# Waits of the tensor engine around the column sums of the modulation projection, in the attention scores and after the recurrent branch

A Trainium2 kernel in raw Bass, reviewed for correctness before it was run.

## The reference

~~~python
import math
import jax, jax.numpy as jnp
from jax import lax
import numpy as np
D_MODEL = 1024
BATCH = 1
SEQ = 256
DEPTH = 1
ATTN_HEAD_DIM = 64
ATTN_Q_HEADS = 16
ATTN_KV_HEADS = 2
ATTN_GROUP = ATTN_Q_HEADS // ATTN_KV_HEADS
ATTN_WIDTH = ATTN_Q_HEADS * ATTN_HEAD_DIM
ATTN_KV_WIDTH = ATTN_KV_HEADS * ATTN_HEAD_DIM
WINDOW = 128
ATTN_BLOCK = 128
HGRN_EXPAND = 128
HGRN_HEADS = D_MODEL // HGRN_EXPAND
HGRN_K = HGRN_EXPAND
HGRN_V = D_MODEL // HGRN_HEADS
HGRN_KEY_WIDTH = HGRN_HEADS * HGRN_K
HGRN_WIDTH = HGRN_HEADS * HGRN_V
CHUNK = 64
FFN_HIDDEN = -(-(8 * D_MODEL) // (3 * 256)) * 256
EPS = 1e-6
NEG_INF = -1e30
IN_SPLITS = (ATTN_WIDTH, ATTN_KV_WIDTH, ATTN_KV_WIDTH,
             HGRN_KEY_WIDTH, HGRN_KEY_WIDTH, HGRN_WIDTH, HGRN_WIDTH,
             D_MODEL, D_MODEL)
IN_WIDTH = sum(IN_SPLITS)
def rmsnorm(x, g):
    xf = x.astype(jnp.float32)
    y = xf * lax.rsqrt(jnp.mean(xf * xf, axis=-1, keepdims=True) + EPS)
    return (y * g.astype(jnp.float32)).astype(x.dtype)
def split_columns(p):
    idx = np.cumsum(np.array(IN_SPLITS))[:-1].tolist()
    return jnp.split(p, idx, axis=-1)
def sliding_window_sink_attention(q, k, v, sinks):
    B, S = q.shape[0], q.shape[1]
    nb = S // ATTN_BLOCK
    qb = q.reshape(B, nb, ATTN_BLOCK, ATTN_KV_HEADS, ATTN_GROUP, ATTN_HEAD_DIM)
    kb = k.reshape(B, nb, ATTN_BLOCK, ATTN_KV_HEADS, ATTN_HEAD_DIM)
    vb = v.reshape(B, nb, ATTN_BLOCK, ATTN_KV_HEADS, ATTN_HEAD_DIM)
    def with_prev(t):
        prev = jnp.concatenate([jnp.zeros_like(t[:, :1]), t[:, :-1]], axis=1)
        return jnp.concatenate([prev, t], axis=2)
    kw, vw = with_prev(kb), with_prev(vb)
    scale = 1.0 / math.sqrt(ATTN_HEAD_DIM)
    scores = jnp.einsum('bnqhgd,bnkhd->bnhgqk', qb, kw).astype(jnp.float32) * scale
    qi = jnp.arange(ATTN_BLOCK)[:, None]
    kj = jnp.arange(2 * ATTN_BLOCK)[None, :]
    rel = qi + ATTN_BLOCK - kj
    key_pos = jnp.arange(nb)[:, None, None] * ATTN_BLOCK - ATTN_BLOCK + kj[None]
    valid = (rel >= 0)[None] & (rel < WINDOW)[None] & (key_pos >= 0)
    scores = jnp.where(valid[None, :, None, None], scores, NEG_INF)
    sink = jnp.broadcast_to(
        sinks.astype(jnp.float32).reshape(1, 1, ATTN_KV_HEADS, ATTN_GROUP, 1, 1),
        scores.shape[:-1] + (1,))
    probs = jax.nn.softmax(jnp.concatenate([scores, sink], axis=-1), axis=-1)[..., :-1]
    out = jnp.einsum('bnhgqk,bnkhd->bnqhgd', probs.astype(v.dtype), vw)
    return out.reshape(B, S, ATTN_WIDTH)
def hgrn2_chunkwise(q, k, v, log_f):
    B, S, H, K = q.shape
    V = v.shape[-1]
    n = S // CHUNK
    def to_chunks(t):
        return t.reshape(B, n, CHUNK, H, t.shape[-1]).transpose(1, 0, 3, 2, 4)
    causal = jnp.tril(jnp.ones((CHUNK, CHUNK), dtype=bool))
    def step(state, inp):
        qc, kc, vc, gc = inp
        b = jnp.cumsum(gc, axis=2)
        b_mid = b[:, :, CHUNK // 2 - 1:CHUNK // 2]
        b_last = b[:, :, -1:]
        a = jnp.einsum('bhck,bhsk->bhcs', qc * jnp.exp(b - b_mid), kc * jnp.exp(b_mid - b))
        a = jnp.where(causal, a, 0.0)
        o = (jnp.einsum('bhcs,bhsv->bhcv', a, vc)
             + jnp.einsum('bhck,bhkv->bhcv', qc * jnp.exp(b), state))
        state = (jnp.exp(b_last)[:, :, 0, :, None] * state
                 + jnp.einsum('bhsk,bhsv->bhkv', kc * jnp.exp(b_last - b), vc))
        return state, o
    s0 = jnp.zeros((B, H, K, V), jnp.float32)
    _, o = lax.scan(step, s0, (to_chunks(q), to_chunks(k), to_chunks(v), to_chunks(log_f)))
    return o.transpose(1, 0, 3, 2, 4).reshape(B, S, H, V)
def hgrn2_branch(hq, hf, hi, hg, lb, norm_g):
    B, S = hq.shape[0], hq.shape[1]
    fp = hf.astype(jnp.float32)
    log_f = jnp.log(lb + (1.0 - lb) * jax.nn.sigmoid(fp))
    k = (1.0 - lb) * jax.nn.sigmoid(-fp)
    q = jax.nn.silu(hq.astype(jnp.float32))
    shp_k = (B, S, HGRN_HEADS, HGRN_K)
    o = hgrn2_chunkwise(q.reshape(shp_k), k.reshape(shp_k),
                        hi.astype(jnp.float32).reshape(B, S, HGRN_HEADS, HGRN_V),
                        log_f.reshape(shp_k))
    o = o * lax.rsqrt(jnp.mean(o * o, axis=-1, keepdims=True) + EPS)
    o = o.reshape(B, S, HGRN_WIDTH) * norm_g.astype(jnp.float32)
    o = o * jax.nn.sigmoid(hg.astype(jnp.float32))
    return o.astype(hq.dtype)
def first_inputs(seed: int = 0) -> dict:
    key = jax.random.key(seed)
    ks = jax.random.split(key, 20)
    D, F = D_MODEL, FFN_HIDDEN
    nrm = lambda k, shape, fan_in: jax.random.normal(k, shape, jnp.float32) * fan_in ** -0.5
    gain = lambda k, shape: 1.0 + 0.05 * jax.random.normal(k, shape, jnp.float32)
    return {
        "x": jax.random.normal(ks[0], (BATCH, SEQ, D), jnp.float32),
        "norm_mix_g": gain(ks[1], (DEPTH, D)),
        "w_in": nrm(ks[2], (DEPTH, D, IN_WIDTH), D),
        "b_in": 0.01 * jax.random.normal(ks[3], (DEPTH, IN_WIDTH), jnp.float32),
        "attn_sinks": 0.5 * jax.random.normal(ks[4], (DEPTH, ATTN_Q_HEADS), jnp.float32),
        "hgrn_lb_logits": gain(ks[5], (DEPTH + 1, HGRN_KEY_WIDTH)),
        "hgrn_norm_g": gain(ks[6], (DEPTH, HGRN_WIDTH)),
        "w_branch_attn": nrm(ks[7], (DEPTH, ATTN_WIDTH, D), ATTN_WIDTH),
        "w_branch_hgrn": nrm(ks[8], (DEPTH, HGRN_WIDTH, D), HGRN_WIDTH),
        "w_out": nrm(ks[9], (DEPTH, D, D), D),
        "norm_ffn_g": gain(ks[10], (DEPTH, D)),
        "w_ffn_gate": nrm(ks[11], (DEPTH, D, F), D),
        "w_ffn_up": nrm(ks[12], (DEPTH, D, F), D),
        "w_ffn_down": nrm(ks[13], (DEPTH, F, D), F),
        "norm_final_g": gain(ks[14], (D,)),
    }
def first_block(x, norm_mix_g, w_in, b_in, attn_sinks, hgrn_lb_logits, hgrn_norm_g,
              w_branch_attn, w_branch_hgrn, w_out, norm_ffn_g, w_ffn_gate, w_ffn_up,
              w_ffn_down, norm_final_g):
    lb_all = jnp.cumsum(jax.nn.softmax(hgrn_lb_logits.astype(jnp.float32), axis=0), axis=0)
    h = x
    for layer in range(DEPTH):
        u = rmsnorm(h, norm_mix_g[layer])
        p = jnp.einsum('bsd,de->bse', u, w_in[layer]) + b_in[layer]
        aq, ak, av, hq, hf, hi, hg, gate_a, gate_b = split_columns(p)
        y_attn = sliding_window_sink_attention(aq, ak, av, attn_sinks[layer])
        y_hgrn = hgrn2_branch(hq, hf, hi, hg, lb_all[layer], hgrn_norm_g[layer])
        ya = jnp.einsum('bse,ed->bsd', y_attn, w_branch_attn[layer])
        yb = jnp.einsum('bse,ed->bsd', y_hgrn, w_branch_hgrn[layer])
        merged = jax.nn.sigmoid(gate_a) * ya + jax.nn.sigmoid(gate_b) * yb
        h = h + jnp.einsum('bsd,de->bse', merged, w_out[layer])
        u = rmsnorm(h, norm_ffn_g[layer])
        z = (jax.nn.silu(jnp.einsum('bsd,df->bsf', u, w_ffn_gate[layer]))
             * jnp.einsum('bsd,df->bsf', u, w_ffn_up[layer]))
        h = h + jnp.einsum('bsf,fd->bsd', z, w_ffn_down[layer])
    return rmsnorm(h, norm_final_g)
D_MIX = D_MODEL
SSD_WIDTH = D_MIX // 2
ATTN_WIDTH_2 = D_MIX - SSD_WIDTH
SSD_HEAD_DIM = 64
SSD_HEADS = SSD_WIDTH // SSD_HEAD_DIM
SSD_GROUPS = 2
SSD_HPG = SSD_HEADS // SSD_GROUPS
SSD_STATE = 128
SSD_CONV = 4
SSD_CHUNK = CHUNK
XBC_DIM = SSD_WIDTH + 2 * SSD_GROUPS * SSD_STATE
ATTN_HEADS = ATTN_WIDTH_2 // ATTN_HEAD_DIM
LEFT_CHUNKS = 8
BAND = (LEFT_CHUNKS + 1) * CHUNK
MAX_REL = 128
N_REL = 2 * MAX_REL + 1
FFN_DIM = 2816
FFN_CONV = 3
ADA_DIM = 6 * D_MODEL
IN_SIZES = (SSD_WIDTH, XBC_DIM, SSD_HEADS, ATTN_WIDTH_2, ATTN_WIDTH_2, ATTN_WIDTH_2)
IN_DIM = sum(IN_SIZES)
IN_SPLITS_2 = [int(v) for v in np.cumsum(IN_SIZES)[:-1]]
def rmsnorm_2(x, w):
    xf = x.astype(jnp.float32)
    y = xf * lax.rsqrt(jnp.mean(xf * xf, axis=-1, keepdims=True) + EPS)
    return (y * w.astype(jnp.float32)).astype(x.dtype)
def causal_dwconv(x, w):
    k, ch = w.shape
    return lax.conv_general_dilated(x, w[:, None, :].astype(x.dtype), window_strides=(1,),
                                    padding=[(k - 1, 0)], dimension_numbers=('NWC', 'WIO', 'NWC'),
                                    feature_group_count=ch)
def ssd_scan(xdt, adt, bm, cm):
    b, s = xdt.shape[:2]
    nc = s // SSD_CHUNK
    L = SSD_CHUNK
    X = xdt.reshape(b, nc, L, SSD_GROUPS, SSD_HPG, SSD_HEAD_DIM)
    A = adt.reshape(b, nc, L, SSD_GROUPS, SSD_HPG)
    Bm = bm.reshape(b, nc, L, SSD_GROUPS, SSD_STATE)
    Cm = cm.reshape(b, nc, L, SSD_GROUPS, SSD_STATE)
    a_cs = jnp.cumsum(A, axis=2)
    seg = a_cs[:, :, :, None] - a_cs[:, :, None]
    causal = jnp.tril(jnp.ones((L, L), dtype=bool))[:, :, None, None]
    decay_ls = jnp.exp(jnp.where(causal, seg, -jnp.inf))
    cb = jnp.einsum('bclgn,bcsgn->bclsg', Cm, Bm)
    y_diag = jnp.einsum('bclsg,bclsge,bcsgep->bclgep', cb, decay_ls, X)
    decay_to_end = jnp.exp(a_cs[:, :, -1:] - a_cs)
    states = jnp.einsum('bclgn,bclge,bclgep->bcgepn', Bm, decay_to_end, X)
    chunk_decay = jnp.exp(a_cs[:, :, -1])
    def step(h, inp):
        st, dec = inp
        return h * dec[..., None, None] + st, h
    _, prev = lax.scan(step, jnp.zeros_like(states[:, 0]),
                       (jnp.moveaxis(states, 1, 0), jnp.moveaxis(chunk_decay, 1, 0)))
    prev = jnp.moveaxis(prev, 0, 1)
    y_off = jnp.einsum('bclgn,bcgepn,bclge->bclgep', Cm, prev, jnp.exp(a_cs))
    return (y_diag + y_off).reshape(b, s, SSD_HEADS, SSD_HEAD_DIM)
def ssd_mixer(z, xbc, dt_raw, conv_w, conv_b, dt_bias, a_log, d_skip, norm_w):
    b, s, _ = xbc.shape
    xbc = jax.nn.silu(causal_dwconv(xbc, conv_w) + conv_b.astype(xbc.dtype))
    xs, bm, cm = jnp.split(xbc.astype(jnp.float32), [SSD_WIDTH, SSD_WIDTH + SSD_GROUPS * SSD_STATE], axis=-1)
    xs = xs.reshape(b, s, SSD_HEADS, SSD_HEAD_DIM)
    bm = bm.reshape(b, s, SSD_GROUPS, SSD_STATE)
    cm = cm.reshape(b, s, SSD_GROUPS, SSD_STATE)
    dt = jax.nn.softplus(dt_raw.astype(jnp.float32) + dt_bias.astype(jnp.float32))
    A = -jnp.exp(a_log.astype(jnp.float32))
    y = ssd_scan(xs * dt[..., None], dt * A, bm, cm)
    y = y + d_skip.astype(jnp.float32)[:, None] * xs
    y = y.reshape(b, s, SSD_WIDTH) * jax.nn.silu(z.astype(jnp.float32))
    return rmsnorm_2(y, norm_w).astype(z.dtype)
def chunk_attention(q, k, v, rel_bias):
    b, s, _ = q.shape
    nc = s // CHUNK
    pad = LEFT_CHUNKS * CHUNK
    qc = q.reshape(b, nc, CHUNK, ATTN_HEADS, ATTN_HEAD_DIM)
    def band(t):
        tp = jnp.pad(t.reshape(b, s, ATTN_HEADS, ATTN_HEAD_DIM), ((0, 0), (pad, 0), (0, 0), (0, 0)))
        tp = tp.reshape(b, nc + LEFT_CHUNKS, CHUNK, ATTN_HEADS, ATTN_HEAD_DIM)
        return jnp.concatenate([tp[:, w:w + nc] for w in range(LEFT_CHUNKS + 1)], axis=2)
    kb, vb = band(k), band(v)
    scores = jnp.einsum('bcqhd,bckhd->bhcqk', qc, kb).astype(jnp.float32) * (ATTN_HEAD_DIM ** -0.5)
    qi = jnp.arange(CHUNK)[:, None]
    kj = jnp.arange(BAND)[None, :]
    rel_idx = jnp.clip(qi - kj + pad, -MAX_REL, MAX_REL) + MAX_REL
    bias = rel_bias.astype(jnp.float32)[:, rel_idx]
    key_pos = jnp.arange(nc)[:, None] * CHUNK - pad + kj
    valid = (key_pos >= 0)[:, None, :]
    scores = jnp.where(valid, scores + bias[:, None], jnp.finfo(jnp.float32).min)
    p = jax.nn.softmax(scores, axis=-1).astype(v.dtype)
    o = jnp.einsum('bhcqk,bckhd->bcqhd', p, vb)
    return o.reshape(b, s, ATTN_WIDTH_2)
def conv_ffn(h, w_up, conv_w, w_down):
    u = causal_dwconv(h @ w_up, conv_w)
    g, val = jnp.split(u, 2, axis=-1)
    return (jax.nn.silu(g) * val) @ w_down
def second_inputs(seed: int = 0) -> dict:
    key = jax.random.key(seed)
    ks = jax.random.split(key, 24)
    f32 = jnp.float32
    nrm = lambda k, shape, sc: jax.random.normal(k, shape, f32) * sc
    u = jax.random.uniform(ks[10], (DEPTH, SSD_HEADS), f32)
    dt0 = jnp.exp(u * (jnp.log(0.1) - jnp.log(0.001)) + jnp.log(0.001))
    return {
        "x": nrm(ks[0], (BATCH, SEQ, D_MODEL), 1.0),
        "c": nrm(ks[1], (BATCH, D_MODEL), 1.0),
        "norm_mix_w": 1.0 + nrm(ks[2], (DEPTH, D_MODEL), 0.05),
        "w_ada": nrm(ks[3], (DEPTH, D_MODEL, ADA_DIM), 0.02),
        "b_ada": nrm(ks[4], (DEPTH, ADA_DIM), 0.02),
        "w_in": nrm(ks[5], (DEPTH, D_MODEL, IN_DIM), D_MODEL ** -0.5),
        "ssd_conv_w": nrm(ks[6], (DEPTH, SSD_CONV, XBC_DIM), SSD_CONV ** -0.5),
        "ssd_conv_b": nrm(ks[7], (DEPTH, XBC_DIM), 0.02),
        "dt_bias": dt0 + jnp.log(-jnp.expm1(-dt0)),
        "a_log": jnp.log(jax.random.uniform(ks[8], (DEPTH, SSD_HEADS), f32, 1.0, 16.0)),
        "d_skip": 1.0 + nrm(ks[9], (DEPTH, SSD_HEADS), 0.1),
        "ssd_norm_w": 1.0 + nrm(ks[11], (DEPTH, SSD_WIDTH), 0.05),
        "rel_bias": nrm(ks[12], (DEPTH, ATTN_HEADS, N_REL), 0.5),
        "w_out": nrm(ks[13], (DEPTH, D_MIX, D_MODEL), D_MIX ** -0.5),
        "norm_ffn_w": 1.0 + nrm(ks[14], (DEPTH, D_MODEL), 0.05),
        "w_up": nrm(ks[15], (DEPTH, D_MODEL, 2 * FFN_DIM), D_MODEL ** -0.5),
        "ffn_conv_w": nrm(ks[16], (DEPTH, FFN_CONV, 2 * FFN_DIM), FFN_CONV ** -0.5),
        "w_down": nrm(ks[17], (DEPTH, FFN_DIM, D_MODEL), FFN_DIM ** -0.5),
        "final_norm_w": 1.0 + nrm(ks[18], (D_MODEL,), 0.05),
    }
def second_block(x, c, norm_mix_w, w_ada, b_ada, w_in, ssd_conv_w, ssd_conv_b, dt_bias, a_log, d_skip,
              ssd_norm_w, rel_bias, w_out, norm_ffn_w, w_up, ffn_conv_w, w_down, final_norm_w):
    c_act = jax.nn.silu(c)
    for l in range(DEPTH):
        mod = (c_act @ w_ada[l] + b_ada[l])[:, None, :]
        sh_m, sc_m, g_m, sh_f, sc_f, g_f = jnp.split(mod, 6, axis=-1)
        h = rmsnorm_2(x, norm_mix_w[l]) * (1 + sc_m) + sh_m
        z, xbc, dt_raw, q, k, v = jnp.split(h @ w_in[l], IN_SPLITS_2, axis=-1)
        y_ssd = ssd_mixer(z, xbc, dt_raw, ssd_conv_w[l], ssd_conv_b[l], dt_bias[l], a_log[l],
                          d_skip[l], ssd_norm_w[l])
        y_att = chunk_attention(q, k, v, rel_bias[l])
        x = x + g_m * (jnp.concatenate([y_ssd, y_att], axis=-1) @ w_out[l])
        h = rmsnorm_2(x, norm_ffn_w[l]) * (1 + sc_f) + sh_f
        x = x + g_f * conv_ffn(h, w_up[l], ffn_conv_w[l], w_down[l])
    return rmsnorm_2(x, final_norm_w)
def setup_inputs(seed=0):
    out = dict(first_inputs(seed))
    for name, value in second_inputs(seed + 1).items():
        if name != "x":
            out[name + "_2"] = value
    return out
def reference(
    x, norm_mix_g, w_in, b_in, attn_sinks, hgrn_lb_logits, hgrn_norm_g, w_branch_attn,
    w_branch_hgrn, w_out, norm_ffn_g, w_ffn_gate, w_ffn_up, w_ffn_down, norm_final_g, c_2,
    norm_mix_w_2, w_ada_2, b_ada_2, w_in_2, ssd_conv_w_2, ssd_conv_b_2, dt_bias_2, a_log_2,
    d_skip_2, ssd_norm_w_2, rel_bias_2, w_out_2, norm_ffn_w_2, w_up_2, ffn_conv_w_2, w_down_2,
    final_norm_w_2,
):
    x = first_block(
        x, norm_mix_g, w_in, b_in, attn_sinks, hgrn_lb_logits, hgrn_norm_g, w_branch_attn,
        w_branch_hgrn, w_out, norm_ffn_g, w_ffn_gate, w_ffn_up, w_ffn_down, norm_final_g,
    )
    return second_block(
        x, c_2, norm_mix_w_2, w_ada_2, b_ada_2, w_in_2, ssd_conv_w_2, ssd_conv_b_2, dt_bias_2,
        a_log_2, d_skip_2, ssd_norm_w_2, rel_bias_2, w_out_2, norm_ffn_w_2, w_up_2,
        ffn_conv_w_2, w_down_2, final_norm_w_2,
    )
_drawn_inputs = setup_inputs
def setup_inputs(seed=0):
    import zlib
    import numpy as np
    out = dict(_drawn_inputs(seed))
    spreads = {}
    factors = {'b_in': 5.032,
     'attn_sinks': 8.0,
     'hgrn_lb_logits': 8.0,
     'hgrn_norm_g': 3.268,
     'norm_mix_w_2': 2.731,
     'ssd_conv_b_2': 8.0,
     'ssd_norm_w_2': 3.632,
     'norm_ffn_w_2': 3.052,
     'd_skip_2': 21.665}
    for name, (base, spread) in spreads.items():
        noise = np.random.default_rng([zlib.crc32(name.encode()), seed]).standard_normal(out[name].shape)
        drawn = base * np.exp(spread * noise) if base else spread * noise
        out[name] = __import__('jax').numpy.asarray(drawn.astype(out[name].dtype))
    for name, factor in factors.items():
        out[name] = (out[name] * factor).astype(out[name].dtype)
    return out
~~~

## The kernel before

This version deadlocked:

~~~text
DeadlockException: Deadlock detected!
simulate(): machine quiescent with 45 timeline(s) still parked — deadlock:
  core 0 I-1911: parked on SemWait { wait: SyncWait { sync_type: semaphore, id: 199, ant_name: Some("scores_done"), wait_mode: sem_ge_imm, wait_value: Some(1), wait_reg: None }, receive_overhead_ns: 7 }
  core 0 I-1913: parked on DeviceAcquire { device: Engine { engine: DVE, component: WAIT_STAGE }, role: OTHER, parts: DeviceParts { mask: 65535, mode: 0 } }
  core 0 I-1915: parked on DeviceAcquire { device: Engine { engine: DVE, component: WAIT_STAGE }, role: OTHER, parts: DeviceParts { mask: 65535, mode: 0 } }
  core 0 I-1917: parked on DeviceAcquire { device: Engine { engine: DVE, component: WAIT_STAGE }, role: OTHER, parts: DeviceParts { mask: 65535, mode: 0 } }
  core 0 I-1920: parked on DeviceAcquire { device: Engine { engine: DVE, component: WAIT_STAGE }, role: OTHER, parts: DeviceParts { mask: 65535, mode: 0 } }
  core 0 I-3867: parked on DeviceAcquire { device: Engine { engine: PE, component: WAIT_STAGE }, role: OTHER, parts: DeviceParts { mask: 65535, mode: 0 } }
  core 0 I-3867: parked on SemWait { wait: SyncWait { sync_type: semaphore, id: 102, ant_name: Some("ada_done"), wait_mode: sem_ge_imm, wait_value: Some(2), wait_reg: None }, receive_overhead_ns: 29 }
  core 0 I-3868: parked on DeviceAcquire { device: Engine { engine: PE, component: WAIT_STAGE }, role: OTHER, parts: DeviceParts { mask: 65535, mode: 0 } }
[cut]
~~~

Parts that the change does not touch are left out, as marked.

~~~python
from contextlib import ExitStack
import concourse.bass as bass
from concourse import mybir
F32 = mybir.dt.float32
F32R = mybir.dt.float32r
BF16 = mybir.dt.bfloat16
U32 = mybir.dt.uint32
ACT = mybir.ActivationFunctionType
ALU = mybir.AluOpType
AX_X = mybir.AxisListType.X
P = 128
D = 1024
KD = D // P
T = 256
TB = T // P
DH = 64
C = 64
FF = 2816
KF = FF // P
EPS = 1e-6
NEG = -1e30
NRAW, NHL = 4, 3
AHEAD = NHL - 1
KP = 4
W = 512
PAR = {}
NPAR = 0
# ... lines 28 to 40 left out
GROUPS = {}
# ... lines 42 to 52 left out
NF = FF // 256
# ... lines 54 to 59 left out
UNITS = [(1, 0, 0, 8, 1), (1, 0, 8, 8, 1), (1, 1, 0, 4, 2), (1, 1, 4, 4, 2), (1, 1, 8, 4, 2), (1, 1, 12, 4, 2),
         (2, 0, 0, 8, 1), (2, 1, 0, 4, 2), (2, 1, 4, 4, 2)]
NU1 = 6
WITH_ADA = [(_n, 1) for _n in ("q0", "q1")]
# ... lines 64 to 131 left out
def build(nc, IN, out):
    TL = timeline()
    panels = [(e[1], e[2]) for e in TL if e[0] == "panel"]
    PIDX = {p: i for i, p in enumerate(panels)}
# ... lines 136 to 141 left out
    SIDX = {s: i for i, s in enumerate(stream)}
# ... lines 143 to 146 left out
    with ExitStack() as ctx:
        on = Signals()
        on.a_exp = ctx.enter_context(nc.semaphore("a_exp"))
        on.abc_psum = ctx.enter_context(nc.semaphore("abc_psum"))
        on.ada_done = ctx.enter_context(nc.semaphore("ada_done"))
        on.ada_psum = ctx.enter_context(nc.semaphore("ada_psum"))
        on.adt = ctx.enter_context(nc.semaphore("adt"))
        on.bcast = ctx.enter_context(nc.semaphore("bcast"))
        on.bm_psum = ctx.enter_context(nc.semaphore("bm_psum"))
        on.cb = ctx.enter_context(nc.semaphore("cb"))
        on.cb_psum = ctx.enter_context(nc.semaphore("cb_psum"))
        on.consts = ctx.enter_context(nc.semaphore("consts"))
        on.conv0 = ctx.enter_context(nc.semaphore("conv0"))
        on.conv_done = ctx.enter_context(nc.semaphore("conv_done"))
        on.dsink = ctx.enter_context(nc.semaphore("dsink"))
        on.dt_abs = ctx.enter_context(nc.semaphore("dt_abs"))
        on.dt_e = ctx.enter_context(nc.semaphore("dt_e"))
        on.dt_ln = ctx.enter_context(nc.semaphore("dt_ln"))
        on.dt_psum = ctx.enter_context(nc.semaphore("dt_psum"))
        on.dtw_hi = ctx.enter_context(nc.semaphore("dtw_hi"))
        on.dtw_lo = ctx.enter_context(nc.semaphore("dtw_lo"))
        on.dve_step = ctx.enter_context(nc.semaphore("dve_step"))
        on.esink = ctx.enter_context(nc.semaphore("esink"))
        on.evac_act = ctx.enter_context(nc.semaphore("evac_act"))
        on.evac_dve = ctx.enter_context(nc.semaphore("evac_dve"))
        on.ext_done = ctx.enter_context(nc.semaphore("ext_done"))
        on.ext_out = ctx.enter_context(nc.semaphore("ext_out"))
        on.g_done = ctx.enter_context(nc.semaphore("g_done"))
        on.hE1 = ctx.enter_context(nc.semaphore("hE1"))
        on.hE2 = ctx.enter_context(nc.semaphore("hE2"))
        on.hE3 = ctx.enter_context(nc.semaphore("hE3"))
        on.hE4 = ctx.enter_context(nc.semaphore("hE4"))
        on.hE5 = ctx.enter_context(nc.semaphore("hE5"))
        on.hKk = ctx.enter_context(nc.semaphore("hKk"))
        on.hKp = ctx.enter_context(nc.semaphore("hKp"))
        on.hQp = ctx.enter_context(nc.semaphore("hQp"))
        on.hQq = ctx.enter_context(nc.semaphore("hQq"))
        on.hS = ctx.enter_context(nc.semaphore("hS"))
        on.h_final = ctx.enter_context(nc.semaphore("h_final"))
        on.hat = ctx.enter_context(nc.semaphore("hat"))
        on.hat_psum = ctx.enter_context(nc.semaphore("hat_psum"))
        on.hb_done = ctx.enter_context(nc.semaphore("hb_done"))
        on.hdl = ctx.enter_context(nc.semaphore("hdl"))
        on.hdm = ctx.enter_context(nc.semaphore("hdm"))
        on.hf_log = ctx.enter_context(nc.semaphore("hf_log"))
        on.hfin = ctx.enter_context(nc.semaphore("hfin"))
        on.hk_done = ctx.enter_context(nc.semaphore("hk_done"))
        on.hkt = ctx.enter_context(nc.semaphore("hkt"))
        on.hkt_psum = ctx.enter_context(nc.semaphore("hkt_psum"))
        on.hkv_psum = ctx.enter_context(nc.semaphore("hkv_psum"))
        on.hq_done = ctx.enter_context(nc.semaphore("hq_done"))
        on.hs_done = ctx.enter_context(nc.semaphore("hs_done"))
        on.hsh = ctx.enter_context(nc.semaphore("hsh"))
        on.in_R2 = ctx.enter_context(nc.semaphore("in_R2"))
        on.in_brow = ctx.enter_context(nc.semaphore("in_brow"))
        on.in_dtw = ctx.enter_context(nc.semaphore("in_dtw"))
        on.in_par = ctx.enter_context(nc.semaphore("in_par"))
        on.in_rel = ctx.enter_context(nc.semaphore("in_rel"))
        on.in_x = [ctx.enter_context(nc.semaphore(f"in_x{b}")) for b in range(4)]
        on.k2_half = ctx.enter_context(nc.semaphore("k2_half"))
        on.kz = ctx.enter_context(nc.semaphore("kz"))
        on.kz_zero = ctx.enter_context(nc.semaphore("kz_zero"))
        on.lb_diff = ctx.enter_context(nc.semaphore("lb_diff"))
        on.lb_sig = ctx.enter_context(nc.semaphore("lb_sig"))
        on.c_silu = ctx.enter_context(nc.semaphore("c_silu"))
        on.merged = ctx.enter_context(nc.semaphore("merged"))
        on.mh = ctx.enter_context(nc.semaphore("mh"))
        on.mixed = ctx.enter_context(nc.semaphore("mixed"))
        on.negb = ctx.enter_context(nc.semaphore("negb"))
        on.negmax = ctx.enter_context(nc.semaphore("negmax"))
        on.o_bcast = ctx.enter_context(nc.semaphore("o_bcast"))
        on.o_copy = ctx.enter_context(nc.semaphore("o_copy"))
        on.o_psum = ctx.enter_context(nc.semaphore("o_psum"))
        on.o_rt = ctx.enter_context(nc.semaphore("o_rt"))
        on.o_rd = ctx.enter_context(nc.semaphore("o_rd"))
        on.o_sq = ctx.enter_context(nc.semaphore("o_sq"))
        on.oss_psum = ctx.enter_context(nc.semaphore("oss_psum"))
        on.ot_done = ctx.enter_context(nc.semaphore("ot_done"))
        on.ot_psum = ctx.enter_context(nc.semaphore("ot_psum"))
        on.out_left = ctx.enter_context(nc.semaphore("out_left"))
        on.out_right = ctx.enter_context(nc.semaphore("out_right"))
        on.panel_done = ctx.enter_context(nc.semaphore("panel_done"))
        on.pool_step = ctx.enter_context(nc.semaphore("pool_step"))
        on.probs = ctx.enter_context(nc.semaphore("probs"))
        on.probs_part = ctx.enter_context(nc.semaphore("probs_part"))
        on.pt_done = ctx.enter_context(nc.semaphore("pt_done"))
        on.pt_part = ctx.enter_context(nc.semaphore("pt_part"))
        on.pt_psum = ctx.enter_context(nc.semaphore("pt_psum"))
        on.pv_done = ctx.enter_context(nc.semaphore("pv_done"))
        on.pv_psum = ctx.enter_context(nc.semaphore("pv_psum"))
        on.act_fetch = ctx.enter_context(nc.semaphore("act_fetch"))
        on.hg_done = ctx.enter_context(nc.semaphore("hg_done"))
        on.sq2_done = ctx.enter_context(nc.semaphore("sq2_done"))
        on.ms2_done = ctx.enter_context(nc.semaphore("ms2_done"))
        on.rt2_done = ctx.enter_context(nc.semaphore("rt2_done"))
        on.rd2_done = ctx.enter_context(nc.semaphore("rd2_done"))
        on.rt_done = ctx.enter_context(nc.semaphore("rt_done"))
        on.rd_done = ctx.enter_context(nc.semaphore("rd_done"))
        on.scores_done = ctx.enter_context(nc.semaphore("scores_done"))
        on.seg = ctx.enter_context(nc.semaphore("seg"))
        on.seg_exp = ctx.enter_context(nc.semaphore("seg_exp"))
        on.sig_part = ctx.enter_context(nc.semaphore("sig_part"))
        on.snh = ctx.enter_context(nc.semaphore("snh"))
        on.snorm_done = ctx.enter_context(nc.semaphore("snorm_done"))
        on.sq_sum = ctx.enter_context(nc.semaphore("sq_sum"))
        on.sq2_sum = ctx.enter_context(nc.semaphore("sq2_sum"))
        on.sq_done = ctx.enter_context(nc.semaphore("sq_done"))
        on.ss_done = ctx.enter_context(nc.semaphore("ss_done"))
        on.stored = ctx.enter_context(nc.semaphore("stored"))
        on.sy = ctx.enter_context(nc.semaphore("sy"))
        on.sy_psum = ctx.enter_context(nc.semaphore("sy_psum"))
        on.tile_done = ctx.enter_context(nc.semaphore("tile_done"))
        on.tmp_done = ctx.enter_context(nc.semaphore("tmp_done"))
        on.u_ready = ctx.enter_context(nc.semaphore("u_ready"))
        on.u_silu = ctx.enter_context(nc.semaphore("u_silu"))
        on.uconv0 = ctx.enter_context(nc.semaphore("uconv0"))
        on.uconv_done = ctx.enter_context(nc.semaphore("uconv_done"))
        on.uh_done = ctx.enter_context(nc.semaphore("uh_done"))
        on.ur_zero = ctx.enter_context(nc.semaphore("ur_zero"))
        on.w_hi = ctx.enter_context(nc.semaphore("w_hi"))
        on.w_lo = ctx.enter_context(nc.semaphore("w_lo"))
        on.x_done = ctx.enter_context(nc.semaphore("x_done"))
        on.x_psum = ctx.enter_context(nc.semaphore("x_psum"))
        on.xc_done = ctx.enter_context(nc.semaphore("xc_done"))
        on.xd = ctx.enter_context(nc.semaphore("xd"))
        on.xd_psum = ctx.enter_context(nc.semaphore("xd_psum"))
        on.xr_zero = ctx.enter_context(nc.semaphore("xr_zero"))
        on.yT_done = ctx.enter_context(nc.semaphore("yT_done"))
        on.yT_psum = ctx.enter_context(nc.semaphore("yT_psum"))
        on.yTh = ctx.enter_context(nc.semaphore("yTh"))
        on.yrt = ctx.enter_context(nc.semaphore("yrt"))
        on.yrd = ctx.enter_context(nc.semaphore("yrd"))
        on.ybcast = ctx.enter_context(nc.semaphore("ybcast"))
        on.ysq = ctx.enter_context(nc.semaphore("ysq"))
        on.yss = ctx.enter_context(nc.semaphore("yss"))
        on.ytmp = ctx.enter_context(nc.semaphore("ytmp"))
        on.yz = ctx.enter_context(nc.semaphore("yz"))
        on.z_silu = ctx.enter_context(nc.semaphore("z_silu"))
        on.z_ready = ctx.enter_context(nc.semaphore("z_ready"))
        on.zh_done = ctx.enter_context(nc.semaphore("zh_done"))
        on.zt_done = ctx.enter_context(nc.semaphore("zt_done"))
        on.raw = [ctx.enter_context(nc.semaphore(f"raw{i}")) for i in range(NRAW)]
        TILE, USED, EV = {}, {}, {}
# ... lines 290 to 311 left out
        def sb(name, shape, dt=F32):
            return ctx.enter_context(nc.sbuf_tensor(name, shape, dt))
# ... lines 314 to 319 left out
        SCRK = 70
# ... lines 321 to 341 left out
        PR, PT, YT = scr(12, 8, P), scr(16, 8, P), scr(20, 512)
        hQp, hKp, hAT, hKT, hS = scr(0, 4, T), scr(4, 4, T), scr(8, 8, P), scr(12, TB, 512), scr(16, 3, 512)
        GA, GB = scr(22, KD, T), scr(30, KD, T)
# ... lines 345 to 347 left out
        XC, XR = scr(0, 8, T), scr(8, 4, T + 3)
        SG, CB, XD = scr(22, 4, 384), scr(28, 384), scr(30, TB, 512)
        sY, sZ, sT = scr(34, 4, T), scr(38, 4, T), scr(42, 4, T)
        q2, k2z, v2, R2 = scr(46, 4, T), scr(50, 8, T), scr(58, TB, 512), scr(62, 8, T)
        TG, ZT = scr(60, 2, T), scr(62, 2, T)
        UR, UC = scr(30, 4, T + 2), scr(36, 4, T)
        OT, OUT = scr(28, KD, T), scr(8, TB, D)
# ... lines 355 to 360 left out
        UT = sb("UT", [P, P], BF16)
        reset = sb("reset", [P, T], BF16)
        R0, R1, R2a, oR0, oR1 = (sb(n, [P, w]) for n, w in (("R0", TB), ("R1", TB), ("R2a", TB), ("oR0", 8), ("oR1", 8)))
        XS, XSS = sb("XS", [P, TB, 4]), sb("XSS", [P, TB])
# ... lines 365 to 371 left out
        RM, NM, DS, ES, SU, RD = (sb(n, [P, 2, 8]) for n in ("RM", "NM", "DS", "ES", "SU", "RD"))
        E5 = sb("E5", [P, 4, 4])
        dtH, dtL = sb("dtH", [P, KD, 8], F32R), sb("dtL", [P, KD, 8], F32R)
        DT, DR, DA, DE, ADT = (sb(n, [P, TB, 8]) for n in ("DT", "DR", "DA", "DE", "ADT"))
        nega, Bs = sb("nega", [P, 8]), sb("Bs", [P, 6, 8])
        ext_dram = nc.dram_tensor("ext_dram", (8, 384), F32).ap()
        ps = ctx.enter_context(nc.psum_tensor("ps", [P, 8, 512], F32))
# ... lines 379 to 388 left out
        FIRST_USE = ("q0", "ba0", "bh0", "out0", "f0", "down0", "xs", "oo0", "u0", "dd0")
        OPND = {"P1": (p1H, p1L), "PY": (pyH, pyL), "Z": (zH, zL)}
# ... lines 391 to 759 left out
        def _(dve):
# ... lines 761 to 920 left out
            for e in TL:
# ... lines 922 to 974 left out
                elif k == "ada_sum":
                    q = e[1]
                    dve.wait_ge(on.ada_psum, q + 1)
                    tt(mod[:, 4 * q:4 * q + 4], adaps, pc("b_ada", 4 * q, 4), ALU.add).then_inc(on.ada_done, 1)
                elif k == "mod":
                    dve.wait_ge(on.ada_done, 12)
                    step(stt(am[:], mod[:, 8:16], 1.0, pc("norm_mix_w_2", 0, 8), ALU.add, ALU.mult))
                    step(stt(af[:], mod[:, 32:40], 1.0, pc("norm_ffn_w_2", 0, 8), ALU.add, ALU.mult))
# ... lines 983 to 1122 left out
                    for x in range(6):
                        c = x if x < 4 else x - 2
                        step(tt(SG[:, :, x * C:(x + 1) * C],
                                sc45.rearrange("p (h n) -> p h n", h=4)[:, :, c * C:(c + 1) * C],
                                Bs[:, x, 4 * g:4 * g + 4].unsqueeze(2).broadcast_to([P, 4, C]), ALU.add))
                    v.tensor_scalar(SG, SG, 0.0, None, ALU.min).then_inc(on.seg, 1)
                    dve.wait_ge(on.seg, g + 1)
                    dve.wait_ge(on.cb_psum, g + 1)
                    step(tt(CB[:, 0:P], ps[:, 6, 0:P], UT[:], ALU.mult))
                    step(v.tensor_copy(CB[:, P:T], ps[:, 6, P:T]))
                    tt(CB[:, T:T + P], ps[:, 6, T:T + P], UT[:], ALU.mult).then_inc(on.cb, 1)
                    dve.wait_ge(on.cb, g + 1)
                    dve.wait_ge(on.seg_exp, g + 1)
                    tt(SG, SG, CB.unsqueeze(1).broadcast_to([P, 4, 384]), ALU.mult).then_inc(on.g_done, 1)
                    dve.wait_ge(on.g_done, g + 1)
                elif k == "sY":
                    g = e[1]
                    dve.wait_ge(on.sy_psum, g + 1)
                    for t in range(2):
                        stt(sY[:, 2 * g + t], XC[:, 2 * g + t], pc("d_skip", 2 * g + t),
                                 ps[:, 7, t * T:(t + 1) * T], ALU.mult, ALU.add).then_inc(on.sy, 1)
                        dve.wait_ge(on.sy, 2 * g + t + 1)
                elif k == "snorm":
                    for t in range(4):
                        dve.wait_ge(*EV["z", t])
                        tt(sY[:, t], sY[:, t], sZ[:, t], ALU.mult).then_inc(on.yz, 1)
                    dve.wait_ge(on.yrt, 1)
                    v.reciprocal(R1[:], R0[:]).then_inc(on.yrd, 1)
                    dve.wait_ge(on.yz, 4)
                    dve.wait_ge(on.ybcast, 1)
                    def low(t):
                        dve.wait_ge(on.snh, t + 1)
                        tt(pyL[:, t], sY[:, t], pyH[:, t].bitcast(F32), ALU.subtract).then_inc(on.snorm_done, 1)
                    for t in range(4):
                        stt(sY[:, t], sY[:, t], pc("ssd_norm_w", t), yrb, ALU.mult, ALU.mult).then_inc(on.ytmp, 1)
                        if t >= 2:
                            low(t - 2)
                    low(2)
                    low(3)
                if k == "norm" and e[1] == 2:
                    v.memset(XR[:, :, 0:3], 0.0).then_inc(on.xr_zero, 1)
                if k == "norm" and e[1] == 3:
                    v.memset(UR[:, :, 0:2], 0.0).then_inc(on.ur_zero, 1)
        @block.tensor
        def _(pe):
            mm = nc.tensor.matmul
            def tr(o, i):
                return nc.tensor.transpose(o, i, ident[:])
            def spread(o, column):
                return mm(o, column.broadcast_to([P, P]), ident[:], start=True, stop=True)
            def turn(k):
                pe.wait_ge(on.ot_done, k + 1)
                for j in range(TB):
                    last = tr(ps[:, 4 + 2 * j + k // 4, (k % 4) * P:(k % 4 + 1) * P], OT[:, k, j * P:(j + 1) * P])
                    if k == KD - 1:
                        last.then_inc(on.ot_psum, 1)
            ada_sums = [0]
            def panel(name, part):
                q = PIDX[name, part]
                g = GROUPS[name]
                k0, nk = g["parts"][part]
                aH, aL = OPND[g["act"]]
                slot = q % NHL
                final = part == len(g["parts"]) - 1
                pe.wait_ge(on.w_lo, SIDX["w", q] + 1)
                def product(t, k):
                    for x, (wt, at_) in enumerate(((wH, aH), (wH, aL), (wL, aH))):
                        st = part == 0 and k == 0 and x == 0
                        en = final and k == nk - 1 and x == 2
                        if t[0] == "cm":
                            last = mm(ps[:, t[1], 0:T], wt[:, slot, k, t[2]:t[2] + P], at_[:, k0 + k, :],
                                      start=st, stop=en)
                        else:
                            last = mm(ps[:, t[1], 0:t[3]], at_[:, k0 + k, t[4] * P:(t[4] + 1) * P],
                                      wt[:, slot, k, t[2]:t[2] + t[3]], start=st, stop=en)
                    return last
                if part == 0 and name in FIRST_USE:
                    for m, t in enumerate(g["tiles"]):
                        if (name, m) in BANKFREE:
                            pe.wait_ge(*BANKFREE[name, m])
                    for k in range(nk):
                        pe.wait_ge(*operand_ready(name, k))
                        for t in g["tiles"]:
                            last = product(t, k)
                else:
                    for m, t in enumerate(g["tiles"]):
                        if part == 0 and (name, m) in BANKFREE:
                            pe.wait_ge(*BANKFREE[name, m])
                        for k in range(nk):
                            if m == 0 and name in FIRST_USE:
                                pe.wait_ge(*operand_ready(name, k0 + k))
                            last = product(t, k)
                        if final:
                            last.then_inc(on.tile_done, 1)
                if not final:
                    last.then_inc(on.panel_done, 1)
            pe.wait_ge(on.pool_step, 5)
            for e in TL:
                k = e[0]
                if k == "load_x":
                    for b in range(4):
                        pe.wait_ge(on.in_x[b], 16)
                        for kk in range(2):
                            for j in range(TB):
                                last = tr(ps[:, 4 + b, kk * T + j * P:kk * T + (j + 1) * P],
                                          xtok[:, j, (2 * b + kk) * P:(2 * b + kk + 1) * P])
                        last.then_inc(on.x_psum, 1)
                elif k == "panel":
                    panel(e[1], e[2])
                elif k == "norm":
                    n = e[1]
                    pe.wait_ge(on.ada_done, ada_sums[0])
                    if n == 0:
                        pe.wait_ge(on.x_done, KD)
                    if n == 4:
                        for kk in range(4, KD - 1):
                            turn(kk)
                        pe.wait_ge(*EV["dd1", 1])
                    sums = ssf if n == 4 else ss
                    for kk in (0, 4, 5, 6, 7) if n else ():
                        if kk:
                            pe.wait_ge(on.sq_done, 8 * n + kk + 1)
                        else:
                            pe.wait_ge(on.sq_sum, n)
                        for j in range(TB):
                            last = mm(sums[:, j:j + 1], SQ[:, kk, j * P:(j + 1) * P], ones[:, 0:1], start=kk == 0,
                                      stop=kk == KD - 1)
                        if n == 2:
                            if kk:
                                pe.wait_ge(on.sq2_done, kk + 1)
                            else:
                                pe.wait_ge(on.sq2_sum, 1)
                            for j in range(TB):
                                last = mm(ss2[:, j:j + 1], SQ2[:, kk, j * P:(j + 1) * P], ones[:, 0:1], start=kk == 0,
                                          stop=kk == KD - 1)
                    if n:
                        last.then_inc(on.ss_done, 1)
                    if n == 4:
                        turn(KD - 1)
                        continue
                    if n == 2:
                        pe.wait_ge(on.rd2_done, 1)
                        for j in range(TB):
                            spread(rb[:, j * P:(j + 1) * P], R2a[:, j:j + 1])
                        for j in range(TB):
                            last = spread(rb2[:, j * P:(j + 1) * P], R1[:, j:j + 1])
                    else:
                        pe.wait_ge(on.rd_done, n + 1)
                        for j in range(TB):
                            last = spread(rb[:, j * P:(j + 1) * P], R1[:, j:j + 1])
                    last.then_inc(on.bcast, 1)
                elif k == "ada_sum":
                    q = e[1]
                    pe.wait_ge(on.w_lo, SIDX["ada", 2 * q + 1] + 1)
                    pe.wait_ge(on.ada_done, q)
                    if q == 0:
                        pe.wait_ge(on.x_done, KD)
                    elif q == 2:
                        pe.wait_ge(on.o_sq, 4)
                    elif q == 7:
                        pe.wait_ge(on.tmp_done, 16)
                    for t in range(4):
                        last = mm(adaps[:, t:t + 1], acc[:, t * P:(t + 1) * P], ones[:, 0:1], start=True, stop=True)
                    last.then_inc(on.ada_psum, 1)
                    ada_sums[0] += 1
                elif k == "scores":
                    u = e[1]
                    kind, n, h0, nh, nk = UNITS[u]
                    if u:
                        pe.wait_ge(on.probs, u)
                    if u > 1:
                        pe.wait_ge(on.yT_done, u - 1)
                    if kind == 1:
                        pe.wait_ge(on.consts, 1)
                        pe.wait_ge(*EV["q1", 3])
                        pe.wait_ge(on.kz, 4)
                        pe.wait_ge(on.ada_done, 2)
                    else:
                        pe.wait_ge(*EV["q2", 3])
                        pe.wait_ge(*EV["k2", 3])
                        pe.wait_ge(on.in_R2, 16)
                        pe.wait_ge(on.seg, 2)
                    for hh in range(nh):
                        h = h0 + hh
                        o = sc45[:, hh * nk * P:(hh + 1) * nk * P]
                        ks = slice(0, nk * P) if n else slice(0, P)
                        if kind == 1:
                            mm(o, identb[:], mask1[:, (2 - nk) * P:2 * P], start=True, stop=False)
                            last = mm(o, aQ[:, h // 2, n * P:(n + 1) * P], aKZ[:, 2 * (h // 8) + h % 2, ks],
                                      start=False, stop=True)
                        else:
                            mm(o, J[:], R2[:, h, (2 - nk) * P:2 * P], start=True, stop=False)
                            mm(o[:, (nk - 1) * P:nk * P], identb[:], mask2[:], start=False, stop=False)
                            last = mm(o, q2[:, h // 2, n * P:(n + 1) * P], k2z[:, h, ks], start=False, stop=True)
                    last.then_inc(on.scores_done, 1)
                elif k == "pt":
                    u = e[1]
                    pe.wait_ge(on.probs, u + 1)
                    if u:
                        pe.wait_ge(on.pv_done, u)
                        pe.wait_ge(on.pt_done, u)
                    if u == NU1:
                        pe.wait_ge(on.sy, 4)
                        pe.wait_ge(on.cb, 2)
                    if u == len(UNITS) - 1:
                        pe.wait_ge(on.ytmp, 4)
                    for b in range(8):
                        last = tr(pt67[:, b * P:(b + 1) * P], PR[:, b, :])
                    last.then_inc(on.pt_psum, 1)
                elif k == "pv":
                    u = e[1]
                    kind, n, h0, nh, nk = UNITS[u]
                    pe.wait_ge(on.pt_done, u + 1)
                    if kind == 1:
                        pe.wait_ge(*EV["kv", 2])
                    else:
                        pe.wait_ge(*EV["v2", 1])
                    for hh in range(nh):
                        h = h0 + hh
                        for kb in range(nk):
                            vv = aV[:, kb, (h // 8) * DH:(h // 8 + 1) * DH] if kind == 1 else v2[:, kb, h * DH:(h + 1) * DH]
                            last = mm(ps[:, 6, hh * DH:(hh + 1) * DH], PT[:, hh * nk + kb, :], vv, start=kb == 0,
                                      stop=kb == nk - 1)
                    last.then_inc(on.pv_psum, 1)
                elif k == "yT":
                    u = e[1]
                    kind, n, h0, nh, nk = UNITS[u]
                    pe.wait_ge(on.pv_done, u + 1)
                    nxt = u + 1 < len(UNITS) and UNITS[u + 1][0] == kind
                    pe.wait_ge(on.probs, u + 1 + nxt)
                    for b in range(nh // 2):
                        last = tr(ps[:, 4, b * P:(b + 1) * P], YT[:, b * P:(b + 1) * P])
                    last.then_inc(on.yT_psum, 1)
                elif k == "hA":
                    s = e[1]
                    pe.wait_ge(on.hKp, s + 1)
                    pe.wait_ge(on.hKk, s + 1)
                    if s == 0:
                        pe.wait_ge(on.yT_done, NU1)
                        pe.wait_ge(on.pv_done, NU1)
                        pe.wait_ge(on.probs, NU1)
                    else:
                        pe.wait_ge(on.o_sq, 2 * s)
                        pe.wait_ge(on.o_rt, s)
                    for j in range(TB):
                        for h in range(4):
                            for c in range(2):
                                t0 = j * P + c * C
                                last = mm(ps[C * c:C * c + C, 4, (4 * j + h) * C:(4 * j + h + 1) * C],
                                          hKp[:, h, t0:t0 + C], hQp[:, h, t0:t0 + C], start=True, stop=True)
                    last.then_inc(on.hat_psum, 1)
                    for j in range(TB):
                        for h in range(4):
                            last = tr(ps[:, 5 + j, h * P:(h + 1) * P], hK[:, h, j * P:(j + 1) * P])
                    last.then_inc(on.hkt_psum, 1)
                elif k == "hB":
                    s = e[1]
                    pe.wait_ge(*EV[f"hi{s}", 1])
                    pe.wait_ge(on.hkt, 2 * s + 2)
                    for c in range(3):
                        r = slice(C * (c % 2), C * (c % 2) + C)
                        for h in range(4):
                            cs = slice(h * P, h * P + P)
                            last = mm(ps[:, (7, 5, 6)[c], cs], hKT[r, c // 2, cs], hV[r, c // 2, cs], start=True,
                                      stop=True)
                        last.then_inc(on.hkv_psum, 1)
                elif k == "hC":
                    s = e[1]
                    pe.wait_ge(on.hat, 2 * s + 2)
                    pe.wait_ge(on.hS, 9 * s + 9)
                    pe.wait_ge(on.hQq, s + 1)
                    for j in range(TB):
                        for h in range(4):
                            o = ps[:, 4 + 3 * j, h * P:(h + 1) * P]
                            cs = slice(h * P, h * P + P)
                            mm(o, hV[:, j, cs], hAT[:, 4 * j + h, :], start=True, stop=False)
                            for c in range(2):
                                if 2 * j + c:
                                    last = mm(o[:, c * C:(c + 1) * C], hS[:, 2 * j + c - 1, cs],
                                              hQ[:, h, j * P + c * C:j * P + (c + 1) * C], start=False, stop=c == 1)
                        last.then_inc(on.o_psum, 1)
                elif k == "hD":
                    s = e[1]
                    pe.wait_ge(on.o_sq, 2 * s + 2)
                    for h in range(4):
                        for j in range(TB):
                            last = mm(ps[:, 5, 2 * h + j:2 * h + j + 1], T2[:, h, j * P:(j + 1) * P], ones[:, 0:1],
                                      start=True, stop=True)
                    last.then_inc(on.oss_psum, 1)
                    pe.wait_ge(on.o_rd, s + 1)
                    for x in range(8):
                        last = spread(ps[:, 5 + x // 4, (x % 4) * P:(x % 4 + 1) * P], oR1[:, x:x + 1])
                    last.then_inc(on.o_bcast, 1)
                elif k == "dt":
                    pe.wait_ge(on.dtw_lo, 1)
                    pe.wait_ge(on.h_final, KD)
                    for j in range(TB):
                        for kk in range(KD):
                            pe.wait_ge(on.u_ready, 16 + kk + 1)
                            js = slice(j * P, (j + 1) * P)
                            for x, (wt, at_) in enumerate(((dtH, p1H), (dtH, p1L), (dtL, p1H))):
                                last = mm(ps[:, 7, j * 8:(j + 1) * 8], at_[:, kk, js], wt[:, kk, :],
                                          start=kk == 0 and x == 0, stop=kk == KD - 1 and x == 2)
                    last.then_inc(on.dt_psum, 1)
                elif k == "xdt":
                    pe.wait_ge(on.xc_done, 1)
                    pe.wait_ge(on.adt, 1)
                    for j in range(TB):
                        for t in range(4):
                            last = tr(ps[:, 6 + j, t * P:(t + 1) * P], XC[:, t, j * P:(j + 1) * P])
                        last.then_inc(on.xd_psum, 1)
                elif k == "sA":
                    g = e[1]
                    pe.wait_ge(on.adt, 1)
                    if g:
                        pe.wait_ge(on.seg, g)
                        pe.wait_ge(on.cb, g)
                    a = sc45.rearrange("p (h n) -> p h n", h=4)
                    for h in range(4):
                        for j in range(TB):
                            last = mm(a[:, h, j * P:(j + 1) * P], ADT[:, j, 4 * g + h:4 * g + h + 1].broadcast_to([P, P]),
                                      CL[:], start=True, stop=True)
                    last.then_inc(on.abc_psum, 1)
                    pe.wait_ge(on.xd, 2)
                    if g == 0:
                        for x, terms in enumerate((((M0, 0),), ((M1, 0),), ((SL, 0),), ((SL, 0), (OL, 1)),
                                                   ((M0, 1),), ((M1, 1),))):
                            for y, (mat, j) in enumerate(terms):
                                last = mm(ps[:, 7, 64 + 8 * x:72 + 8 * x], mat[:], ADT[:, j, :], start=y == 0,
                                          stop=y == len(terms) - 1)
                        last.then_inc(on.bm_psum, 1)
                    pe.wait_ge(on.xc_done, 2)
                    mm(ps[:, 6, 0:T], XC[:, 4 + g, 0:P], XC[:, 6 + g, :], start=True, stop=True)
                    last = mm(ps[:, 6, T:T + P], XC[:, 4 + g, P:T], XC[:, 6 + g, P:T], start=True, stop=True)
# ... lines 1457 to 1484 left out
INPUTS = ["x", "w_in", "b_in", "w_branch_attn", "w_branch_hgrn", "w_out", "w_ffn_gate", "w_ffn_up", "w_ffn_down",
          "w_ada_2", "w_in_2", "w_out_2", "w_up_2", "w_down_2"]
def kernel(**inputs):
# ... lines 1488 to 1507 left out
    for name, a in given.items():
        arrays["in_" + name] = a
        IN[name] = nc.dram_tensor("in_" + name, a.shape, mybir.dt.from_np(a.dtype), kind="ExternalInput").ap()
    out = nc.dram_tensor("out", (1, T, D), F32, kind="ExternalOutput").ap()
# ... lines 1512 to 1514 left out
~~~

## The change

The modulation vector of the second block is summed in twelve groups of 512 columns, streamed beside weight panels and placed where the tensor engine has room. With fewer groups carried by the early panels, only the first sum comes before the attention scores. The scores therefore wait for as many evacuated sums as the tensor engine has issued so far, taken from the build-time counter `ada_sums`. The wait for the recurrent branch to release its PSUM banks moves to sum 1, now the first sum after that branch.

~~~diff
--- before.py
+++ after.py
@@ -1276,9 +1276,9 @@
                     pe.wait_ge(on.w_lo, SIDX["ada", 2 * q + 1] + 1)
                     pe.wait_ge(on.ada_done, q)
                     if q == 0:
                         pe.wait_ge(on.x_done, KD)
-                    elif q == 2:
+                    elif q == 1:
                         pe.wait_ge(on.o_sq, 4)
                     elif q == 7:
                         pe.wait_ge(on.tmp_done, 16)
                     for t in range(4):
@@ -1295,9 +1295,9 @@
                     if kind == 1:
                         pe.wait_ge(on.consts, 1)
                         pe.wait_ge(*EV["q1", 3])
                         pe.wait_ge(on.kz, 4)
-                        pe.wait_ge(on.ada_done, 2)
+                        pe.wait_ge(on.ada_done, ada_sums[0])
                     else:
                         pe.wait_ge(*EV["q2", 3])
                         pe.wait_ge(*EV["k2", 3])
                         pe.wait_ge(on.in_R2, 16)
~~~

## The check

The check is the build for the chip, then a run in the instruction-level simulator with its race detector on. The run must end, and the outputs must be finite and agree with the reference within bounds. The ways it can end:

A. it passes
B. a data race: two accesses to the same memory (SBUF, PSUM or DRAM) that nothing orders, a PSUM bank conflict among them
C. a semaphore race: a wait that different increments can meet, or an increment or clear that is not ordered with a wait and can change what the wait sees
D. deadlock or hang: instructions wait on each other for ever, whether the build finds the cycle, the simulator stops, or the run times out
E. NaN or inf turns up in an output or on the way
F. wrong values: finite, but they differ from the reference by more than the check allows
G. a read of memory that was never written or still holds another tile's data, or an access out of bounds
H. the build refuses the kernel: no space, an operand or instruction that the hardware rules do not allow, or a check of the builder such as low-precision accumulation
I. the chip stops the program with an error

## The review, before the run

**The old hang.** PE stood on `ada_done >= 2` while DVE stood on `scores_done >= 1`. `ada_done` rises only on DVE, in `ada_sum`, after `ada_psum >= q + 1`. `WITH_ADA` begins with one part each of q0 and q1, and a sum needs two pieces (`SIDX["ada", 2 * q + 1]`). That fits one sum before the first scores, so a second increment could never arrive.

**New wait in scores.** `ada_sums[0]` counts the sums PE has already emitted at this point of `TL`. Each has an `ada_sum` entry in the same `TL` on DVE, so the value is reachable if DVE is not blocked earlier. In the old trace DVE had reached the `scores_done` wait, past its earlier entries. Waiting for exactly the emitted sums also protects `adaps` if it shares a bank with `sc45`, because DVE has read the last sum before the score matmuls write. `norm` already uses the same idiom. `ada_sums` is defined in the same function and raised after the matmuls. Safe.

**`q == 1` waits on `o_sq >= 4`.**
- Reachable total: `hA` waits for `2 * s` and `hD` for `2 * s + 2`, with s = 0 and 1. So `o_sq` ends at 4.
- The wait is satisfiable only if sum 1 stands after `hC` of s = 1 in PE order. If a panel among the scores or the recurrent steps carried piece 3, PE would wait for its own later work. The old code had this wait on sum 2. With one sum ahead of the scores, sum 1 should be the first after the branch. The lines that build `TL` are left out, so this is inferred.
- Without the move, sum 1 could write `adaps` while the outputs of `hC` in banks 4 and 7 are still being read, if `adaps` lies in one of them and sum 1 stands before `hD` of s = 1. The move closes that.
- Sums 2 and later need no such wait, since PE is in order and has already passed sum 1.

**`q == 7` waits on `tmp_done >= 16`, unchanged.** This is the place to trust least. The count looks like eight per norm, so 16 means norm 1 has read `rb`. If sum 7 is the first after norm 1, 7 is still right. If an earlier sum is the first after norm 1, it lacks the wait. PE could then write `adaps` while DVE reads `rb`, if the two share a bank. Even then, a sum placed after a whole FFN group is ordered through `operand_ready` for all eight k, which should follow the reads of `rb`.

**The accumulator `acc`.** Pieces of group q+1 may overwrite `acc` only after PE has read group q. Sum 1 now waits until late in the branch. If the engine filling `acc` met pieces of group 2 before weights that PE needs earlier, that would be a cycle. The lookahead is short (`AHEAD` is 2) and sum 2 had the same position relative to its pieces before, so this looks unlikely.

**Counts and values.**
- `ada_psum` and `ada_done` rise once per sum, twelve in all, and `mod` waits for 12.
- `pe.wait_ge(on.ada_done, q)` keeps consecutive sums from overwriting `adaps` before DVE reads it.
- Each `adaps` column is its own `start=True, stop=True` matmul, so no accumulation stays open across the change.
- Both increments come from one engine in order, so no wait can be met by competing increments.
- Second-block scores do not use this wait. They are ordered through `EV["q2", 3]`, which follows norm 2 and its `ada_done` wait.
- Arithmetic, shapes, dtypes and allocations are untouched.

The two edits agree with each other and with the trace. What remains is the hidden placement of the later sums.

Chances: A 0.64, B 0.13, C 0.03, D 0.13, E 0.01, F 0.03, G 0.01, H 0.01, I 0.01.

Forecast: A.

## The result

The version passed the check.

## Why

**The earlier hang, in code order.** The earlier run stopped with a wait on `ada_done` for 2, listed at I-3867 beside the PE wait stage, and a wait on `scores_done` for 1 at I-1911. The DVE instructions listed after it are parked on DVE's own wait stage.

In PE's order, `pe.wait_ge(on.ada_done, 2)` stands before the score matmuls, and their last one carries `.then_inc(on.scores_done, 1)`. The second `ada_done` increment needs sum 1, since DVE waits for `ada_psum` at `q + 1` before it adds and raises `ada_done`. So PE, in `scores`, waited for an increment that starts from its own sum 1. DVE waited for scores that PE had not issued.

**Where sum 1 stands.** The new run shows that it lies behind the first block's scores. Sum 1 now waits for `o_sq >= 4` and the run ended, so PE had already issued what raises `o_sq` that far. The incrementing line is left out. The waits `2 * s` in `hA` and `2 * s + 2` in `hD` indicate that it follows `hC`. The first `hA` waits for `yT_done` at `NU1`, which is 6, so all six first-block score units come earlier. The diff touches no timeline line, so this held before as well.

**The new wait in `scores`.** `ada_sums[0]` is raised while the PE program is built, once per sum already written into PE's order. At the first block's scores it is therefore at most 1. Both engines walk the same `TL`, so DVE's entry for that sum precedes its scores entry. The increment is reachable, and PE never asks for a sum that it has yet to issue. A constant one too high, or the counter plus one, would bring the hang back. A constant too low might let scores run before DVE has read `adaps`, if the two share a bank. That variant was not run.

**The moved `q == 1` wait.** It makes the first sum behind the recurrent branch wait until the squares of that branch are counted. `hC` writes banks 4 and 7 (`4 + 3 * j`). If `adaps` lies in one of them and sum 1 stands before `hD` of s = 1, sum 1 without the wait could write while another engine reads. Behind that `hD`, whose own wait is `o_sq >= 4`, the moved wait would add nothing. The address of `adaps` and the exact place of sum 1 are in lines left out, so the need for this edit is not settled, and a version with only the first edit was not run. Had sum 1 stood before the scores, this wait would itself have hung PE on its own later `hC`. Sums after sum 1 are covered because PE runs in order.

**Reuse of `adaps` between sums.** `pe.wait_ge(on.ada_done, q)` holds sum q until DVE has read sum q-1. Each column is a matmul with `start=True, stop=True`. `mod` waits for 12, which matches 48 columns taken four at a time.

**What stays open.** The unchanged `tmp_done >= 16` at `q == 7` passed under the race detector. Whether that wait, an operand wait or plain placement does the ordering is not shown. PE's wait on `w_lo` before it reads `acc` is printed, but the order that keeps `acc` from being refilled too early is in lines left out; the run showed no hang, race or failing value there.

## On a chip

No run on a chip is shown. The Trainium skill's page on PSUM says that two engines in one bank and quadrant at once raise an error and can corrupt data, so an order that held only through simulated timing around `adaps` would matter there. The code shows semaphore waits at these places, but the bank of `adaps` is in a line left out.

## The review in hindsight

The forecast was right. The deciding step was to read the old wait as one for a sum that PE had not yet issued, and then to see that `ada_sums[0]` counts only sums already behind PE in its own order. The review also named the condition on the second edit: the wait on `o_sq` is satisfiable "only if sum 1 stands after `hC` of s = 1 in PE order". The passing run supports that placement, which the review had marked as inferred.

One argument was looser than it needed to be. It rested "one sum before the first scores" on the two entries of `WITH_ADA` and the two pieces per sum, although the timeline itself is left out. The old trace, which the review did use for the new wait, gave firmer ground: PE was parked for 2 with no `scores_done` increment yet, while DVE was parked at the first scores and so past its own earlier entries. The doubts about `q == 7` and `acc` did not turn into faults, and the printed lines could not close either.

## What to carry to other kernels

When work is moved along an in-order engine's program, check every constant wait whose count assumed the old placement. A wait for an increment that begins with the same engine's later instruction can never be met, as the earlier run shows. A count taken at build time from what has already been issued follows the placement. A bank guard tied to a particular trip must be checked again when the work it guards moves, and any work of the waiting engine that the guard's increment depends on must lie earlier in that engine's order.
